# A change to a kernel

A Trainium2 kernel in Tile. Each change is traced through the code before it is run; then its result is given, and at the end why.

## The inputs

From the reference program:

~~~python
D_MODEL = 1024
BATCH = 1
SEQ = 256
DEPTH = 2
CONV_WIDTH = 512
CONV_A_K = 3
N_HEADS = 8
HEAD_DIM = 64
ATTN_WIDTH = N_HEADS * HEAD_DIM
ROT_DIM = HEAD_DIM // 4
ROPE_THETA = 500000.0
MOBA_BLOCK = 256
MOBA_TOPK = 3
Q_CHUNK = 64
LRU_WIDTH = 512
LRU_BLOCKS = 8
LRU_BLOCK_DIM = LRU_WIDTH // LRU_BLOCKS
CONV_C_K = 4
LRU_C = 8.0
N_BRANCHES = 3
IN_COLS = 3 * CONV_WIDTH + 3 * ATTN_WIDTH + 2 * LRU_WIDTH + N_BRANCHES * D_MODEL
D_FF = 2816
N_EXPERTS = 8
TOP_K = 2
EXPERT_FF = 3584
EPS = 1e-6
NEG = -1e30
kernel_name = "hybrid_gated_conv_moba_rglru_moe"
_drawn_inputs = setup_inputs
def setup_inputs(seed: int = 0) -> dict:
    key = jax.random.key(seed)
    ks = iter(jax.random.split(key, 32))
    L = DEPTH
    n_dense = (DEPTH + 1) // 2
    n_moe = DEPTH // 2
    def nrm(shape, fan_in):
        return jax.random.normal(next(ks), shape, jnp.float32) * (fan_in ** -0.5)
    def gain(shape):
        return 1.0 + 0.02 * jax.random.normal(next(ks), shape, jnp.float32)
    def bias(shape):
        return 0.02 * jax.random.normal(next(ks), shape, jnp.float32)
    a0 = jax.random.uniform(next(ks), (L, LRU_WIDTH), jnp.float32, 0.9, 0.999)
    return {
        "x": jax.random.normal(next(ks), (BATCH, SEQ, D_MODEL), jnp.float32),
        "norm_mix": gain((L, D_MODEL)),
        "w_in": nrm((L, D_MODEL, IN_COLS), D_MODEL),
        "conv_a_w": nrm((L, CONV_A_K, CONV_WIDTH), CONV_A_K),
        "wo_a": nrm((L, CONV_WIDTH, D_MODEL), CONV_WIDTH),
        "q_norm": gain((L, HEAD_DIM)),
        "k_norm": gain((L, HEAD_DIM)),
        "wo_b": nrm((L, ATTN_WIDTH, D_MODEL), ATTN_WIDTH),
        "conv_c_w": nrm((L, CONV_C_K, LRU_WIDTH), CONV_C_K),
        "conv_c_b": bias((L, LRU_WIDTH)),
        "rg_w_r": nrm((L, LRU_BLOCKS, LRU_BLOCK_DIM, LRU_BLOCK_DIM), LRU_BLOCK_DIM),
        "rg_b_r": bias((L, LRU_WIDTH)),
        "rg_w_i": nrm((L, LRU_BLOCKS, LRU_BLOCK_DIM, LRU_BLOCK_DIM), LRU_BLOCK_DIM),
        "rg_b_i": bias((L, LRU_WIDTH)),
        "rg_lambda": jnp.log(a0 / (1.0 - a0)),
        "wo_c": nrm((L, LRU_WIDTH, D_MODEL), LRU_WIDTH),
        "w_o": nrm((L, D_MODEL, D_MODEL), D_MODEL),
        "norm_ffn": gain((L, D_MODEL)),
        "ffn_w_gate": nrm((n_dense, D_MODEL, D_FF), D_MODEL),
        "ffn_w_up": nrm((n_dense, D_MODEL, D_FF), D_MODEL),
        "ffn_w_down": nrm((n_dense, D_FF, D_MODEL), D_FF),
        "moe_router": nrm((n_moe, D_MODEL, N_EXPERTS), D_MODEL),
        "moe_w_gate": nrm((n_moe, N_EXPERTS, D_MODEL, EXPERT_FF), D_MODEL),
        "moe_w_up": nrm((n_moe, N_EXPERTS, D_MODEL, EXPERT_FF), D_MODEL),
        "moe_w_down": nrm((n_moe, N_EXPERTS, EXPERT_FF, D_MODEL), EXPERT_FF),
    }
def setup_inputs(seed=0):
    import zlib
    import numpy as np
    out = dict(_drawn_inputs(seed))
    spreads = {}
    factors = {'q_norm': 4.356, 'k_norm': 6.474, 'rg_b_r': 8.0, 'rg_b_i': 6.767}
    for name, (base, spread) in spreads.items():
        noise = np.random.default_rng([zlib.crc32(name.encode()), seed]).standard_normal(out[name].shape)
        drawn = base * np.exp(spread * noise) if base else spread * noise
        out[name] = __import__('jax').numpy.asarray(drawn.astype(out[name].dtype))
    for name, factor in factors.items():
        out[name] = (out[name] * factor).astype(out[name].dtype)
    return out
~~~

## The kernel

This version passes the check below. Parts that the changes do not touch are left out, as marked.

~~~python
from collections import deque
import numpy as np
import concourse.bass as bass
import concourse.tile as tile
from concourse import mybir
from concourse._compat import with_exitstack
F32 = mybir.dt.float32
FR = mybir.dt.float32r
I32 = mybir.dt.int32
AF = mybir.ActivationFunctionType
OP = mybir.AluOpType
AX = mybir.AxisListType
PSUM = bass.MemoryType.PSUM
P = 128
D = 1024
KT = 8
S = 256
L = 2
NH = 8
NE = 8
F1 = 2816
FT1 = F1 // P
F2 = 3584
NC2 = F2 // 512
EPS = 1e-6
CAP = 128
RAWS = 4
K_ID, K_SUT, K_IOTA, K_MASK = 0, 128, 256, 384
K_COS = 640
K_SIN = 896
K_HSEL = 1152
K_TRI = 1154
K_N = 1218
Q_NM = 0
Q_NF = 16
Q_CA = 32
Q_CC = 56
Q_CB = 88
Q_BR = 96
Q_BI = 104
Q_LAM = 112
Q_QK = 120
Q_RT = 128
Q_N = 192
SWAP = list(range(8, 16)) + list(range(8)) + list(range(16, 32))
XA, BA, CA, QQ, KK, VV, XC, GC, GATE = range(9)
def _b(ap, pos, shape):
    return ap.unsqueeze(pos).to_broadcast(shape)
@with_exitstack
def trunk(ctx, tc, xt, cst, par, rgw, w_in, w_br, w_o, f_gu, f_d, m_g, m_u, m_d, out):
    nc = tc.nc
    dve, act, pe = nc.vector, nc.scalar, nc.tensor
    const = ctx.enter_context(tc.tile_pool(name="const", bufs=1))
    state = ctx.enter_context(tc.tile_pool(name="state", bufs=1))
    raws = ctx.enter_context(tc.tile_pool(name="raws", bufs=3))
    parts = ctx.enter_context(tc.tile_pool(name="parts", bufs=3))
    acts = ctx.enter_context(tc.tile_pool(name="acts", bufs=2))
    xT = state.tile([P, KT, S], F32, name="xT")
    par_t = const.tile([P, Q_N], F32, name="par_t")
    cst_t = const.tile([P, K_N], F32, name="cst_t")
    ones = const.tile([P, P], F32, name="ones")
    nc.gpsimd.memset(ones, 1.0)
    act.dma_start(par_t, par)
    for j in range(4):
# ... lines 65 to 75 left out
    eps_t = const.tile([P, 1], F32, name="eps_t")
    dve.memset(eps_t, EPS)
    sp2 = const.tile([P, 8], F32, name="sp2")
    sp4 = const.tile([P, 8], F32, name="sp4")
    hb = const.tile([P, 16], F32, name="hb")
    def softplus_consts():
        lam = par_t[:, Q_LAM:Q_LAM + 8]
        dve.tensor_scalar(hb, par_t[:, Q_BR:Q_BR + 16], 0.5, None, OP.mult)
        t = [const.tile([P, 8], F32, name=f"spt{i}") for i in range(5)]
        a, e, s, q, w = t
        dve.tensor_scalar(a, lam, -1.0, None, OP.mult)
        dve.tensor_tensor(a, a, lam, OP.max)
        act.activation(e, a, AF.Exp, scale=-1.0)
        dve.tensor_scalar(s, e, 2.0, None, OP.add)
        dve.reciprocal(s, s)
        dve.tensor_tensor(s, s, e, OP.mult)
        dve.tensor_tensor(q, s, s, OP.mult)
        dve.memset(w, 1.0 / 15)
        for n in (13, 11, 9, 7, 5, 3, 1):
            dve.tensor_tensor(w, w, q, OP.mult)
            dve.tensor_scalar(w, w, 1.0 / n, None, OP.add)
        dve.tensor_tensor(w, w, s, OP.mult)
        dve.tensor_scalar(a, lam, -1.0, 0.0, OP.mult, OP.max)
        dve.tensor_scalar(w, w, 2.0, None, OP.mult)
        dve.tensor_tensor(w, w, a, OP.add)
        dve.tensor_scalar(sp2, w, -2.0, None, OP.mult)
        dve.tensor_scalar(sp4, w, -4.0, None, OP.mult)
    U = 1024
    def load(src, n, pieces=1):
        raw = raws.tile([P, 4096], F32, tag="raw", name="raw")
        step = n // pieces
        for i in range(pieces):
            nc.sync.dma_start(raw[:, i * step:(i + 1) * step], src[:, i * step:(i + 1) * step])
        return raw
    def split(raw, o, n):
        hi = parts.tile([P, U], FR, tag="whi", name="whi")
        lo = parts.tile([P, U], FR, tag="wlo", name="wlo")
        r = raw[:, o:o + n]
        act.copy(hi[:, :n], r)
        dve.tensor_tensor(lo[:, :n], r, hi[:, :n].bitcast(F32), OP.subtract)
        return hi, lo
    def mm3(ps, wh, wl, xh, xl, first, last):
        pe.matmul(ps, wh, xh, start=first, stop=False)
        pe.matmul(ps, wh, xl, start=False, stop=False)
        pe.matmul(ps, wl, xh, start=False, stop=last)
    def split_act(hi, lo, src, scale=None):
        if scale is None:
            act.copy(hi, src)
            dve.tensor_tensor(lo, src, hi.bitcast(F32), OP.subtract)
        else:
            act.activation(hi, src, AF.Copy, scale=scale)
            dve.scalar_tensor_tensor(lo, src, scale, hi.bitcast(F32), OP.mult, OP.subtract)
    psums = []
    def bank(tag, bufs, name):
        return psums[-1].tile([P, 512], F32, tag=tag, bufs=bufs, name=name)
    def bank2(tag, bufs, name):
        return bank(tag, bufs, name).rearrange("p (a b) -> p a b", a=2)
    class Flow:
        def __init__(self):
            self.next = None
            self.queue = deque()
        def push(self, *fs):
            self.queue.extend(fs)
        def flush(self, n=None):
            while self.queue and (n is None or n > 0):
                self.queue.popleft()()
                n = None if n is None else n - 1
        def until(self, mark):
            while mark not in done:
                self.queue.popleft()()
        def step(self, prep, mm, fill=1):
            cur, self.next = self.next, (prep(), mm, fill)
            if cur is not None:
                cur[1](cur[0])
                self.flush(cur[2])
        def end(self):
            cur, self.next = self.next, None
            if cur is not None:
                cur[1](cur[0])
                self.flush(cur[2])
    flow = Flow()
    done = set()
    def blocks(src, nk, xs, evac, pieces=1, fill=1):
        st = {}
        def prep(i):
            def f():
                if i == 0:
                    st["raw"] = load(src, nk * 512, pieces)
                return split(st["raw"], i * U, U)
            return f
        def mm(i):
            def f(w):
                xh, xl = xs()
                hi, lo = w
                n = U // (nk * P)
                for b in range(n):
                    blk_ = i * n + b
                    if blk_ % 2 == 0:
                        st["ps"] = bank2("mm", 4, "ps_mm")
                    for k in range(nk):
                        o = (b * nk + k) * P
                        mm3(st["ps"][:, blk_ % 2], hi[:, o:o + P], lo[:, o:o + P], xh[:, k], xl[:, k], k == 0, k == nk - 1)
                    if blk_ % 2 == 1:
                        evac(blk_ // 2, st["ps"])
            return f
        for i in range(nk * 512 // U):
            flow.step(prep(i), mm(i), fill)
    class Norm:
        def __init__(self, col):
            self.g = par_t[:, col:col + KT]
            self.xh = acts.tile([P, KT, S], FR, tag="hh", name="xgh")
            self.xl = acts.tile([P, KT, S], FR, tag="hl", name="xgl")
            self.ps = bank("sm", 3, "ps_st")
        def pair(self, j):
            for k in (2 * j, 2 * j + 1):
                split_act(self.xh[:, k], self.xl[:, k], xT[:, k], self.g[:, k:k + 1])
            sq = acts.tile([P, 2, S], F32, tag="sq", bufs=2, name="sq")
            act.activation(sq, xT[:, 2 * j:2 * j + 2], AF.Square)
            def sums():
                for b in range(2):
                    pe.matmul(self.ps[:, :S], ones, sq[:, b], start=j + b == 0, stop=j == 3 and b == 1)
            flow.push(sums)
        def finish(self):
            rstd = acts.tile([P, S], F32, tag="rstd", name="rstd")
            act.activation(rstd, self.ps[:, :S], AF.Sqrt, bias=eps_t, scale=1.0 / D)
            dve.reciprocal(rstd, rstd)
            self._rb = _b(rstd, 1, [P, 2, S])
            done.add(id(self))
        @property
        def rb(self):
            flow.until(id(self))
            return self._rb
        def raw_parts(self):
            return self.xh, self.xl
        def parts(self):
            return self.hh, self.hl
        def normed(self):
            def one(j):
                def f():
                    if j == 0:
                        self.hh = acts.tile([P, KT, S], FR, tag="hh", name="nh")
                        self.hl = acts.tile([P, KT, S], FR, tag="hl", name="nl")
                    t = acts.tile([P, 2, S], F32, tag="sq", bufs=2, name="xr")
                    dve.tensor_tensor(t, xT[:, 2 * j:2 * j + 2], self.rb, OP.mult)
                    for b in range(2):
                        k = 2 * j + b
                        split_act(self.hh[:, k], self.hl[:, k], t[:, b], self.g[:, k:k + 1])
                return f
            return [one(j) for j in range(4)]
    class Norms:
        def __init__(self, col):
            self.col = col
        def pair(self, j):
            if j == 0:
                self.norm = Norm(self.col)
            self.norm.pair(j)
            if j == 3:
                flow.push(self.norm.finish)
    def mixer(l, norm, mp):
        def t2(name, bufs=2, dt=F32):
            return mp.tile([P, 2, S], dt, tag=name, bufs=bufs, name=name)
        rg_t = mp.tile([P, 2, 4, P], F32, tag="rg", name="rg")
        act.dma_start(rg_t, rgw[l])
        xcp = mp.tile([P, 4, S + 3], F32, tag="xcp", name="xcp")
        nc.gpsimd.memset(xcp[:, :, 0:3], 0.0)
        xcv = [t2("xcv") for _ in range(2)]
        gl = [t2("gl") for _ in range(2)]
        ccw = par_t[:, Q_CC + 16 * l:Q_CC + 16 * l + 16].rearrange("p (k b) -> p k b", k=4)
        ccb = par_t[:, Q_CB + 4 * l:Q_CB + 4 * l + 4]
        def ev_xc(j, ps):
            dve.tensor_tensor(xcp[:, 2 * j:2 * j + 2, 3:S + 3], ps, norm.rb, OP.mult)
            def conv():
                for b in range(2):
                    f = 2 * j + b
                    o = xcv[j][:, b]
                    act.activation(o, xcp[:, f, 3:S + 3], AF.Identity, bias=ccb[:, f:f + 1], scale=ccw[:, 3, f:f + 1])
                    for k in range(3):
                        dve.scalar_tensor_tensor(o, xcp[:, f, k:k + S], ccw[:, k, f:f + 1], o, OP.mult, OP.add)
            flow.push(conv)
        def ev_gc(j, ps):
            g = gl[j]
            dve.tensor_tensor(g, ps, norm.rb, OP.mult)
            def gelu():
                w = t2("gw", 1)
                act.activation(w, g, AF.Square, scale=0.044715 ** 0.5)
                dve.scalar_tensor_tensor(w, w, 1.0, g, OP.add, OP.mult)
                act.activation(w, w, AF.Tanh, scale=0.7978845608028654)
                dve.scalar_tensor_tensor(g, w, 1.0, g, OP.add, OP.mult)
            flow.push(gelu)
        ch = mp.tile([P, 4, S], FR, tag="brh", bufs=2, name="ch")
        cl = mp.tile([P, 4, S], FR, tag="brl", bufs=2, name="cl")
        def recur(j):
            st = {}
            def gates():
                z = [bank2("sm", 3, "ps_z") for _ in range(2)]
                tr, ti = t2("l1", 1), t2("l2", 1)
                for i, t in ((0, tr), (1, ti)):
                    for b in range(2):
                        pe.matmul(z[i][:, b], rg_t[:, i, 2 * j + b], xcv[j][:, b], start=True, stop=True)
                    for b in range(2):
                        c = 8 * i + 4 * l + 2 * j + b
                        act.activation(t[:, b], z[i][:, b], AF.Tanh, bias=hb[:, c:c + 1], scale=0.5)
                st.update(tr=tr, ti=ti)
            def decay():
                tr, ti = st["tr"], st["ti"]
                a, w = t2("l3", 1), t2("l4", 1)
                for b in range(2):
                    f = 4 * l + 2 * j + b
                    act.activation(a[:, b], tr[:, b], AF.Exp, bias=sp4[:, f:f + 1], scale=sp4[:, f:f + 1])
                    act.activation(tr[:, b], tr[:, b], AF.Tanh, bias=sp2[:, f:f + 1], scale=sp2[:, f:f + 1])
                dve.scalar_tensor_tensor(w, a, 1.0, tr, OP.add, OP.mult)
                dve.tensor_scalar(w, w, 0.0, None, OP.min)
                dve.tensor_scalar(a, w, 1.0, None, OP.add)
                dve.scalar_tensor_tensor(w, a, 1.0, w, OP.add, OP.mult)
                dve.scalar_tensor_tensor(ti, ti, 1.0, xcv[j], OP.add, OP.mult)
                act.activation(w, w, AF.Sqrt, scale=-1.0)
                st.update(a=a, w=w)
            def scan():
                a, w, ti, tr = st["a"], st["w"], st["ti"], st["tr"]
                dve.tensor_tensor(ti, ti, w, OP.mult)
                for b in range(2):
                    dve.tensor_tensor_scan(tr[:, b], a[:, b], ti[:, b], 0.0, op0=OP.mult, op1=OP.add)
                dve.scalar_tensor_tensor(ti, gl[j], 0.25, tr, OP.mult, OP.mult)
                split_act(ch[:, 2 * j:2 * j + 2], cl[:, 2 * j:2 * j + 2], ti)
                if j == 1:
                    done.add(f"c{l}")
            return [gates, decay, scan]
        cv = {}
# ... lines 304 to 306 left out
        def ev_qk(i):
            gain = par_t[:, Q_QK + 4 * l + 2 * i:Q_QK + 4 * l + 2 * i + 2]
            def ev(j, ps):
                sh = t2("sh", 1)
                sq = t2("sq2", 1)
                r = mp.tile([P, 2, S], F32, tag=f"qk{i}{j}", name=f"qk{i}{j}")
                act.activation(sq, ps, AF.Square)
                dve.stream_shuffle(sh, ps, SWAP)
                dve.scalar_tensor_tensor(r, ps, gain[:, 0:1], _b(cosT, 1, [P, 2, S]), OP.mult, OP.mult)
                def sums():
                    for b in range(2):
                        for tt in range(2):
                            f = 2 * j + b
                            pe.matmul(ps_s[:, i, tt, 2 * f:2 * f + 2], sq[:, b, tt * P:tt * P + P], hsel, start=True, stop=True)
                flow.push(sums)
                dve.scalar_tensor_tensor(sh, sh, gain[:, 1:2], _b(sinT, 1, [P, 2, S]), OP.mult, OP.mult)
                dve.tensor_tensor(r, r, sh, OP.add)
                qk[i][j] = r
            return ev
        rqk = mp.tile([P, 2, 2, 8], F32, tag="rqk", name="rqk")
        rq = rqk[:, 0]
        def qk_stats():
            act.activation(rqk, ps_s, AF.Sqrt, bias=eps_t)
            dve.reciprocal(rqk, rqk)
            kx = mp.tile([P, 2, 8, 64], F32, tag="xcp", name="kx")
            for t in range(2):
                act.copy(kx[:, t], _b(rqk[:, 1, t], 2, [P, 8, 64]))
            cv["kx"] = kx
        def k_scale(j):
            def f():
                pk = bank2("sm", 3, "ps_k")
                for b in range(2):
                    f_ = 2 * j + b
                    for t in range(2):
                        w = cv["kx"][:, t, 2 * f_:2 * f_ + 2].rearrange("p h d -> p (h d)")
                        pe.matmul(pk[:, b, t * P:t * P + P], w, ident, start=True, stop=True)
                dve.tensor_tensor(qk[1][j], qk[1][j], pk, OP.mult)
            return f
        v = mp.tile([P, 2, 512], F32, tag="v", name="v")
        def values():
            st = {}
            def prep(i):
                def f():
                    if i == 0:
                        st["raw"] = load(w_in[l, VV], 4096)
                        st["ps"] = [bank("mm", 4, "ps_v") for _ in range(2)]
                    return split(st["raw"], i * U, U)
                return f
            def mm(i):
                def f(w):
                    hi, lo = w
                    hh, hl = norm.parts()
                    for t in range(2):
                        ts = slice(t * P, t * P + P)
                        for k in (2 * i, 2 * i + 1):
                            o = (k % 2) * 512
                            pe.matmul(st["ps"][t], hh[:, k, ts], hi[:, o:o + 512], start=k == 0, stop=False)
                            pe.matmul(st["ps"][t], hh[:, k, ts], lo[:, o:o + 512], start=False, stop=False)
                            pe.matmul(st["ps"][t], hl[:, k, ts], hi[:, o:o + 512], start=False, stop=k == KT - 1)
                    if i == 3:
                        for t in range(2):
                            act.copy(v[:, t], st["ps"][t])
                return f
            for i in range(4):
                flow.step(prep(i), mm(i))
        def ev_xa(j, ps):
            if j == 0:
                cv["xa"] = [t2("xcv") for _ in range(2)]
                cv["ua"] = mp.tile([P, 4, S + 2], F32, tag="xcp", name="ua")
                nc.gpsimd.memset(cv["ua"][:, :, 0:2], 0.0)
                cv["ah"] = mp.tile([P, 4, S], FR, tag="brh", bufs=2, name="ah")
                cv["al"] = mp.tile([P, 4, S], FR, tag="brl", bufs=2, name="al")
            act.copy(cv["xa"][j], ps)
        caw = par_t[:, Q_CA + 12 * l:Q_CA + 12 * l + 12].rearrange("p (k b) -> p k b", k=3)
        def ev_ca(j, ps):
            ua, xa = cv["ua"], cv["xa"]
            dve.tensor_tensor(ua[:, 2 * j:2 * j + 2, 2:S + 2], xa[j], ps, OP.mult)
            for b in range(2):
                f = 2 * j + b
                o = xa[j][:, b]
                act.activation(o, ua[:, f, 2:S + 2], AF.Copy, scale=caw[:, 2, f:f + 1])
                for k in range(2):
                    dve.scalar_tensor_tensor(o, ua[:, f, k:k + S], caw[:, k, f:f + 1], o, OP.mult, OP.add)
        def ev_ba(j, ps):
            w = t2("gw", 1)
            dve.tensor_tensor(w, cv["xa"][j], ps, OP.mult)
            split_act(cv["ah"][:, 2 * j:2 * j + 2], cv["al"][:, 2 * j:2 * j + 2], w)
        bo = {}
        def head(h):
# ... lines 396 to 398 left out
            def scores():
                if h == 0:
                    bo["h"] = mp.tile([P, 4, S], FR, tag="brh", bufs=2, name="bh")
                    bo["l"] = mp.tile([P, 4, S], FR, tag="brl", bufs=2, name="bl")
# ... lines 403 to 406 left out
                sm = mp.tile([P, 384], F32, tag="sm", bufs=2, name="sm")
                mx = mp.tile([P, 6], F32, tag="mx", bufs=4, name="mx")
# ... lines 409 to 420 left out
            def turn():
                pt = bank("sm", 3, "ps_pt")
                for i in range(3):
                    pe.transpose(pt[:, i * P:i * P + P], st["sm"][:, i * P:i * P + P], ident)
                st["pT"] = mp.tile([P, 384], F32, tag="pT", bufs=2, name="pT")
                act.copy(st["pT"], pt[:, 0:384])
            def values():
                if h % 2 == 0:
                    bo["ps"] = bank("sm", 3, "ps_o")
                po, pT = bo["ps"], st["pT"]
                v0, v1 = v[:, 0, h * 64:h * 64 + 64], v[:, 1, h * 64:h * 64 + 64]
                pe.matmul(po[pb, 0:128], v0, pT[:, 0:128], start=True, stop=True)
                pe.matmul(po[pb, 128:256], v0, pT[:, 128:256], start=True, stop=False)
                pe.matmul(po[pb, 128:256], v1, pT[:, 256:384], start=False, stop=True)
                if h % 2 == 1:
                    split_act(bo["h"][:, f], bo["l"][:, f], po[:, 0:256])
                if h == NH - 1:
                    done.add(f"b{l}")
            return scores, turn, values
        mg = mp.tile([P, KT, S], F32, tag="mg", name="mg")
        mo = {}
        def branch(i, n, ys, mark=None):
            sig = {}
            for hf in range(2):
                def ev_g(j, ps):
                    t = t2("gt", 3)
                    act.activation(t, ps, AF.Tanh, scale=0.5)
                    sig[j] = t
                def ev_y(j, ps, hf=hf):
# ... lines 450 to 456 left out
                    if n == 2:
                        if q == 0:
                            mo["h"] = acts.tile([P, KT, S], FR, tag="hh", name="mh")
                            mo["l"] = acts.tile([P, KT, S], FR, tag="hl", name="ml")
# ... lines 461 to 488 left out
    def mix_out(l, ms, after):
        for hf in range(2):
            def ev_o(j, ps, hf=hf):
                q = 4 * hf + 2 * j
                dve.tensor_tensor(xT[:, q:q + 2], xT[:, q:q + 2], ps, OP.add)
                after(q // 2)
            blocks(w_o[l, hf], KT, ms, ev_o)
        flow.end()
    def ffn(norm, after, fp):
        th = fp.tile([P, FT1, S], FR, name="th")
        tl = fp.tile([P, FT1, S], FR, name="tl")
        flow.push(*norm.normed())
        hold = {}
        def ev(c, late):
            def f(j, ps):
                if j == 0:
                    s = fp.tile([P, 2, S], F32, tag="s", bufs=2, name="s")
                    if not late:
                        dve.tensor_tensor(s, ps, norm.rb, OP.mult)
                        act.activation(s, s, AF.Silu)
                    else:
                        act.activation(s, ps, AF.Silu)
                    hold["s"] = s
                else:
                    s = hold["s"]
                    if not late:
                        dve.tensor_tensor(s, s, norm.rb, OP.mult)
                    dve.tensor_tensor(s, s, ps, OP.mult)
                    split_act(th[:, 2 * c:2 * c + 2], tl[:, 2 * c:2 * c + 2], s)
            return f
        for c in range(F1 // 256):
            late = c > 1
            blocks(f_gu[c], KT, norm.parts if late else norm.raw_parts, ev(c, late))
        for m in range(KT):
            st = {}
            tiles = [(o, min(8, FT1 - o)) for o in range(0, FT1, 8)]
            def prep(i, m=m, st=st):
                def f():
                    if i == 0:
                        st["raw"] = load(f_d[m], FT1 * P)
                    return split(st["raw"], tiles[i][0] * P, tiles[i][1] * P)
                return f
            def mm(i, m=m, st=st):
                def f(w):
                    hi, lo = w
                    if i == 0:
                        st["ps"] = bank("mm", 4, "ps_d")
                    for n in range(tiles[i][1]):
                        k = tiles[i][0] + n
                        mm3(st["ps"][:, :S], hi[:, n * P:n * P + P], lo[:, n * P:n * P + P], th[:, k], tl[:, k],
                            k == 0, k == FT1 - 1)
                    if i == 2:
                        dve.tensor_tensor(xT[:, m], xT[:, m], st["ps"][:, :S], OP.add)
                        if m % 2 == 1:
                            after(m // 2)
                return f
            for i in range(3):
                flow.step(prep(i), mm(i))
        flow.end()
    class Moe:
        def __init__(self, ep):
            self.ep = ep
            self.n_raw = 0
            self.g = par_t[:, Q_NF + 8:Q_NF + 16]
        def tile(self, shape, name, dt=F32, bufs=1, tag=None):
            return self.ep.tile(shape, dt, tag=tag or name, bufs=bufs, name=name)
        def pair(self, j):
            if j == 0:
                self.xg = self.tile([P, KT, S], "xg", tag="xh")
                self.h2h = acts.tile([P, 2, D], FR, tag="hh", name="h2h")
                self.h2l = acts.tile([P, 2, D], FR, tag="hl", name="h2l")
                self.ps_l = [bank("sm", 3, "ps_l") for _ in range(2)]
                self.ps_v = [bank(t, b, "ps_v") for t, b in (("sm", 3), ("at", 1))]
            sq = acts.tile([P, 2, S], F32, tag="sq", bufs=2, name="sq")
            act.activation(sq, xT[:, 2 * j:2 * j + 2], AF.Square)
            for k in (2 * j, 2 * j + 1):
                dve.tensor_scalar(self.xg[:, k], xT[:, k], self.g[:, k:k + 1], None, OP.mult)
            def sums():
                for b in range(2):
                    k = 2 * j + b
                    for t in range(2):
                        ts = slice(t * P, t * P + P)
                        pe.matmul(self.ps_l[t][:, 0:8], self.xg[:, k, ts], router[:, k], start=k == 0, stop=k == KT - 1)
                        pe.matmul(self.ps_v[t][:, 0:1], sq[:, b, ts], ones[:, 0:1], start=k == 0, stop=k == KT - 1)
            def turn():
                ps = bank2("mm", 4, "ps_tr")
                for t in range(2):
                    for b in range(2):
                        pe.transpose(ps[:, t, b * P:b * P + P], self.xg[:, 2 * j + b, t * P:t * P + P], ident)
                c = slice(256 * j, 256 * j + 256)
                split_act(self.h2h[:, :, c], self.h2l[:, :, c], ps)
            flow.push(sums, turn)
        def route(self):
            T = self.tile
            lg = T([P, 2, 8], "lg")
            for t in range(2):
                dve.tensor_copy(lg[:, t], self.ps_l[t][:, 0:8])
            gt, eq, sel = T([P, 2, 8, 8], "gt"), T([P, 2, 8, 8], "eq"), T([P, 2, 8], "sel")
            la, lb = _b(lg, 2, [P, 2, 8, 8]), _b(lg, 3, [P, 2, 8, 8])
            dve.tensor_tensor(gt, la, lb, OP.is_gt)
            dve.tensor_tensor(eq, la, lb, OP.is_equal)
            dve.tensor_tensor(eq, eq, _b(tri, 1, [P, 2, 8, 8]), OP.mult)
            dve.tensor_tensor(gt, gt, eq, OP.add)
            dve.tensor_reduce(sel, gt, AX.X, OP.add)
            dve.tensor_scalar(sel, sel, 1.5, None, OP.is_lt)
            ps_r = bank("at", 1, "ps_r")
            pe.matmul(ps_r[:, 0:8], sut, sel[:, 0], start=True, stop=True)
            pe.matmul(ps_r[:, 8:16], sut, sel[:, 1], start=True, stop=False)
            pe.matmul(ps_r[:, 8:16], ones, sel[:, 0], start=False, stop=True)
            self.rk = T([P, 2, 8], "rk")
            dve.scalar_tensor_tensor(self.rk, ps_r[:, 0:16].rearrange("p (t e) -> p t e", t=2), 1.0, sel, OP.add, OP.mult)
            self.lg, self.sel, self.ps_r = lg, sel, ps_r
        def weigh(self):
            T = self.tile
            lg, sel, ps_r = self.lg, self.sel, self.ps_r
            rt = T([P, 2], "rt")
            for t in range(2):
                act.activation(rt[:, t:t + 1], self.ps_v[t][:, 0:1], AF.Sqrt, bias=eps_t, scale=1.0 / D)
            dve.reciprocal(rt, rt)
            pe.matmul(ps_r[:, 16:24], ones, sel[:, 0], start=True, stop=False)
            pe.matmul(ps_r[:, 16:24], ones, sel[:, 1], start=False, stop=True)
            cmax, self.cint = T([P, 1], "cmax"), T([P, 1], "cint", I32)
            dve.tensor_reduce(cmax, ps_r[:, 16:24], AX.X, OP.max)
            dve.tensor_copy(self.cint, cmax)
            cf, m1 = T([P, 2, 8], "cf"), T([P, 2], "m1")
            dve.tensor_tensor(lg, lg, _b(rt, 2, [P, 2, 8]), OP.mult)
            dve.tensor_reduce(m1, lg, AX.X, OP.max)
            dve.tensor_tensor(cf, lg, _b(m1, 2, [P, 2, 8]), OP.subtract)
            act.activation(cf, cf, AF.Exp)
            dve.tensor_tensor(cf, cf, sel, OP.mult)
            dve.tensor_reduce(m1, cf, AX.X, OP.add)
            dve.reciprocal(m1, m1)
            dve.tensor_tensor(cf, cf, _b(m1, 2, [P, 2, 8]), OP.mult)
            self.rt, self.cf = rt, cf
        def start_acc(self):
            self.acc = self.tile([P, 2, D], "acc")
            for t in range(2):
                for q in range(2):
                    ps = bank("sm", 2, "ps_tr")
                    for i in range(4):
                        pe.transpose(ps[:, i * P:i * P + P], xT[:, 4 * q + i, t * P:t * P + P], ident)
                    act.copy(self.acc[:, t, 512 * q:512 * q + 512], ps)
        def gather(self, p, rk):
            oh = self.tile([P, 2, 2, P], "oh", FR, bufs=2)
# ... lines 633 to 635 left out
            if p % 2 == 0:
                xh = acts.tile([P, KT, 2, P], FR, tag="hh", name="xh")
                xl = acts.tile([P, KT, 2, P], FR, tag="hl", name="xl")
            else:
                xh = self.tile([P, KT, 2, P], "xh", FR)
                xl = self.tile([P, KT, 2, P], "xl", FR)
            fs = []
            for f in range(KT):
                def one(f=f):
                    ps = bank2("sm", 2, "ps_x")
                    for i, src in ((0, self.h2h), (1, self.h2l)):
                        for t in range(2):
                            pe.matmul(ps[:, i], src[:, t, f * P:f * P + P], oh[:, t].rearrange("p e s -> p (e s)"),
                                      start=t == 0, stop=t == 1)
                    act.copy(xh[:, f].rearrange("p e s -> p (e s)"), ps[:, 0])
                    dve.tensor_copy(xl[:, f].rearrange("p e s -> p (e s)"), ps[:, 1])
                fs.append(one)
            return xh, xl, oh, fs
        def slot_rstd(self, p, oh):
            ps = bank("sm", 2, "ps_rs")
            for e in range(2):
                for t in range(2):
                    pe.matmul(ps[:, e:e + 1], oh[:, t, e].bitcast(F32), self.rt[:, t:t + 1], start=t == 0, stop=t == 1)
            rs = self.tile([P, 2], "rs", bufs=2)
            dve.tensor_copy(rs, ps[:, 0:2])
            return rs
        def coefs(self, e, rk):
            cc = self.tile([P, 2, P], "cc")
            for t in range(2):
                dve.tensor_scalar(cc[:, t], iota, rk[:, t, e:e + 1], self.cf[:, t, e:e + 1], OP.is_equal, OP.mult)
            ps = bank("sm", 2, "ps_c")
            for t in range(2):
                pe.transpose(ps[:, t * P:t * P + P], cc[:, t], ident)
            ct = self.tile([P, S], "ct", bufs=2)
            act.copy(ct, ps[:, 0:S])
            return ct
        def raw(self, src):
            r = self.n_raw % RAWS
            self.n_raw += 1
            raw = (raws if r < 3 else self.ep).tile([P, 4096], F32, tag="raw", bufs=3 if r < 3 else RAWS - 3, name="raw")
            nc.sync.dma_start(raw, src)
            return raw
        def experts(self, rk, first):
            st = {}
            def gate_up(e, c, i):
                tiles = []
                src = (m_g, m_u)[i]
                hold = {}
                def prep(n):
                    def f():
                        if n == 0:
                            hold["raw"] = self.raw(src[e, c])
                        return split(hold["raw"], n * U, U)
                    return f
                def mm(n):
                    def f(w):
                        hi, lo = w
                        xh, xl = st["x", e // 2][:2]
                        if n == 0:
                            hold["ps"] = bank("gu", 4, "ps_gu")
                        ps = hold["ps"]
                        for k in (2 * n, 2 * n + 1):
                            o = (k % 2) * 512
                            pe.matmul(ps, xh[:, k, e % 2], hi[:, o:o + 512], start=k == 0, stop=False)
                            pe.matmul(ps, xh[:, k, e % 2], lo[:, o:o + 512], start=False, stop=False)
                            pe.matmul(ps, xl[:, k, e % 2], hi[:, o:o + 512], start=False, stop=k == KT - 1)
                        if n == 3:
                            rs = st["rs", e // 2][:, e % 2:e % 2 + 1]
                            if i == 0:
                                s = self.tile([P, 512], "s", bufs=2)
                                act.activation(s, ps, AF.Silu, scale=rs)
                                st["s", e, c] = s
                            else:
                                s = st["s", e, c]
                                dve.scalar_tensor_tensor(s, ps, rs, s, OP.mult, OP.mult)
                    return f
                for n in range(4):
                    flow.step(prep(n), mm(n))
            def turn(e, c):
                s = st["s", e, c]
                ps = bank("sm", 2, "ps_tt")
                for i in range(4):
                    pe.transpose(ps[:, i * P:i * P + P], s[:, i * P:i * P + P], ident)
                th = self.tile([P, 512], "th", FR, bufs=2)
                tl = self.tile([P, 512], "tl", FR, bufs=2)
                split_act(th, tl, ps)
                st["t", e, c] = th, tl
            def down(e, c):
                hold = {}
                def prep(n):
                    def f():
                        if n == 0:
                            hold["raw"] = self.raw(m_d[e, c])
                        return split(hold["raw"], n * U, U)
                    return f
                def mm(n):
                    def f(w):
                        hi, lo = w
                        if c == 0 and n == 0:
                            st["y", e] = [bank("y", 2, "ps_y") for _ in range(2)]
                        th, tl = st["t", e, c]
                        ts = slice(n * P, n * P + P)
                        for q in range(2):
                            a, z = c == 0 and n == 0, c == NC2 - 1 and n == 3
                            os, y = slice(q * 512, q * 512 + 512), st["y", e][q]
                            pe.matmul(y, th[:, ts], hi[:, os], start=a, stop=False)
                            pe.matmul(y, th[:, ts], lo[:, os], start=False, stop=False)
                            pe.matmul(y, tl[:, ts], hi[:, os], start=False, stop=z)
                        if c == NC2 - 1 and n == 3:
                            y = self.tile([P, D], "y")
                            for q in range(2):
                                act.copy(y[:, q * 512:q * 512 + 512], st["y", e][q])
                            st["ys", e] = y
                    return f
                for n in range(4):
                    flow.step(prep(n), mm(n))
            def combine(e, q, t):
                def f():
                    ps = bank("sm", 2, "ps_cb")
                    pe.matmul(ps, st["ct", e][:, t * P:t * P + P], st["ys", e][:, q * 512:q * 512 + 512], start=True, stop=True)
                    a = self.acc[:, t, q * 512:q * 512 + 512]
                    dve.tensor_tensor(a, a, ps, OP.add)
                return f
            def begin(p):
                def f():
                    xh, xl, oh, fs = self.gather(p, rk)
                    st["x", p] = xh, xl, oh
                    flow.queue.extendleft(reversed(fs + [lambda: st.__setitem__(("rs", p), self.slot_rstd(p, oh))]))
                return f
            seq = [(e, c) for e in range(NE) for c in range(NC2)]
            begin(0)()
            if first:
                fs = [flow.queue.popleft() for _ in range(KT)]
                for f in fs:
                    f()
                self.weigh()
                flow.push(self.start_acc)
                flow.flush(1)
            else:
                flow.flush()
            for n, (e, c) in enumerate(seq):
                gate_up(e, c, 0)
                if n:
                    turn(*seq[n - 1])
                gate_up(e, c, 1)
                if n:
                    down(*seq[n - 1])
                    if c == 0:
                        flow.push(*[combine(e - 1, q, t) for q in range(2) for t in range(2)])
                if c == 2:
                    flow.push(lambda e=e: st.__setitem__(("ct", e), self.coefs(e, rk)))
                if c == 3 and e % 2 == 1 and e + 1 < NE:
                    flow.push(begin(e // 2 + 1))
            turn(*seq[-1])
            down(*seq[-1])
            flow.end()
            flow.flush()
            for q in range(2):
                for t in range(2):
                    combine(NE - 1, q, t)()
    with tc.tile_pool(name="psA", bufs=1, space=PSUM) as ps:
        psums.append(ps)
        norm = Norm(Q_NM)
        for j in range(4):
            norm.pair(j)
        flow.push(norm.finish)
        with tc.tile_pool(name="mix0", bufs=1) as pool:
            ms = mixer(0, norm, pool)
        nxt = Norms(Q_NF)
        mix_out(0, ms, nxt.pair)
        norm = nxt.norm
        nxt = Norms(Q_NM + 8)
        with tc.tile_pool(name="ffn", bufs=1) as pool:
            ffn(norm, nxt.pair, pool)
        with tc.tile_pool(name="mix1", bufs=1) as pool:
            ms = mixer(1, nxt.norm, pool)
        ep = ctx.enter_context(tc.tile_pool(name="moe", bufs=1))
        m = Moe(ep)
        mix_out(1, ms, m.pair)
        flow.flush()
        m.route()
    with tc.tile_pool(name="psB", bufs=1, space=PSUM) as ps:
        psums.append(ps)
        m.experts(m.rk, True)
        def store():
            for t in range(2):
                for q in range(2):
                    c = slice(512 * q, 512 * q + 512)
                    nc.sync.dma_start(out[t * P:t * P + P, c], m.acc[:, t, c])
        store()
        rk2 = m.tile([P, 2, 8], "rk2")
        dve.tensor_scalar(rk2, m.rk, float(-CAP), None, OP.add)
        most = nc.values_load(m.cint[0:1, 0:1], min_val=0, max_val=S)
        with tc.If(most > CAP):
            m.experts(rk2, False)
            store()
def _consts():
# ... lines 833 to 852 left out
def _feat(a, n):
    a = np.asarray(a)
    a = a.reshape(a.shape[:-1] + (n, P))
    return np.moveaxis(a, -1, 0).reshape(P, -1)
def _layout(i):
# ... lines 858 to 861 left out
    for l in range(L):
        for g in (i["q_norm"][l], i["k_norm"][l]):
            qk += [np.tile(g, 2), np.tile(g[partner], 2)]
    par = np.concatenate([
        _feat(i["norm_mix"], 8), _feat(i["norm_ffn"], 8), _feat(i["conv_a_w"], 4), _feat(i["conv_c_w"], 4),
        _feat(i["conv_c_b"], 4), _feat(i["rg_b_r"], 4), _feat(i["rg_b_i"], 4), _feat(i["rg_lambda"], 4),
        np.stack(qk, 1), i["moe_router"][0].reshape(KT, P, NE).transpose(1, 0, 2).reshape(P, 64)], 1)
    rg = np.zeros((L, P, 2, 4, P), np.float32)
    for n, w in enumerate((i["rg_w_r"], i["rg_w_i"])):
# ... lines 871 to 873 left out
    def cols(w, width):
        k, n = w.shape[-2:]
        w = w.reshape(w.shape[:-2] + (k // P, P, n // width, width))
        m = w.ndim
        return w.transpose(tuple(range(m - 4)) + (m - 2, m - 3, m - 4, m - 1))
    def fixed(w):
        c = cols(w, P)
        s = c.shape
        c = c.reshape(s[:-4] + (s[-4] // 4, 4) + s[-3:])
        c = np.moveaxis(c, -4, -3)
        return c.reshape(c.shape[:-3] + (-1,))
# ... lines 885 to 890 left out
    f_d = cols(i["ffn_w_down"][0], P).reshape(KT, P, FT1 * P)
    m_g, m_u = (cols(i[n][0], 512).reshape(NE, NC2, P, 4096) for n in ("moe_w_gate", "moe_w_up"))
    m_d = i["moe_w_down"][0].reshape(NE, NC2, 4, P, D).transpose(0, 1, 3, 2, 4).reshape(NE, NC2, P, 4096)
    xt = i["x"][0].T.reshape(KT, P, S).transpose(1, 0, 2)
    a = dict(xt=xt, cst=_consts(), par=par, rgw=rg, w_in=w_in, w_br=w_br, w_o=w_o, f_gu=f_gu, f_d=f_d, m_g=m_g, m_u=m_u, m_d=m_d)
    return {k: np.ascontiguousarray(v) for k, v in a.items()}
def kernel(**inputs):
    import concourse.bacc as bacc
    from concourse.bass_utils import run_bass_kernel_spmd
    arrays = {f"in_{k}": v for k, v in _layout(inputs).items()}
    nc = bacc.Bacc("TRN2", target_bir_lowering=False, num_devices=1)
    args = [nc.dram_tensor(k, a.shape, mybir.dt.from_np(a.dtype), kind="ExternalInput").ap() for k, a in arrays.items()]
    args.append(nc.dram_tensor("out_0_dram", (S, D), F32, kind="ExternalOutput").ap())
    with tile.TileContext(nc) as tc:
        trunk(tc, *args)
    r = run_bass_kernel_spmd(nc, [arrays], core_ids=[0])
    return r.results[0]["out_0_dram"].reshape(1, S, D)
~~~

## The check

Each version is built for the chip and then run in the instruction-level simulator with its race detector on. The run must end, and the outputs must be finite and agree with the reference within bounds. A version can fail by a data race, a semaphore race, a deadlock, NaN or inf, wrong values, a read of memory that it has not written, or a refusal by the build. The simulator fills memory that was never written with NaN and refuses most reads of bytes that still belong to an earlier tile. Tile gives a tile its slot at its first write; tiles of one tag take their slots in the order in which the code first writes them, while other ready work may be reordered; a deadlock over slots is found when the kernel is built.

## Change 1, to the kernel above

~~~diff
--- before.py
+++ after.py
@@ -25,6 +25,7 @@
 EPS = 1e-6
 CAP = 128
 RAWS = 4
+AHEAD = 2
 K_ID, K_SUT, K_IOTA, K_MASK = 0, 128, 256, 384
 K_COS = 640
 K_SIN = 896
@@ -132,10 +133,18 @@
         return bank(tag, bufs, name).rearrange("p (a b) -> p a b", a=2)
     class Flow:
         def __init__(self):
-            self.next = None
+            self.ahead = deque()
             self.queue = deque()
+            self.lag = []
         def push(self, *fs):
             self.queue.extend(fs)
+        def soon(self, *fs):
+            self.lag.extend(fs)
+        def settle(self):
+            while self.lag:
+                lag, self.lag = self.lag, []
+                for f in lag:
+                    f()
         def flush(self, n=None):
             while self.queue and (n is None or n > 0):
                 self.queue.popleft()()
@@ -144,15 +153,19 @@
             while mark not in done:
                 self.queue.popleft()()
         def step(self, prep, mm, fill=1):
-            cur, self.next = self.next, (prep(), mm, fill)
-            if cur is not None:
-                cur[1](cur[0])
-                self.flush(cur[2])
+            self.ahead.append((prep(), mm, fill))
+            if len(self.ahead) > AHEAD:
+                self.run()
+        def run(self):
+            w, mm, fill = self.ahead.popleft()
+            lag, self.lag = self.lag, []
+            mm(w)
+            for f in lag:
+                f()
+            self.flush(fill)
         def end(self):
-            cur, self.next = self.next, None
-            if cur is not None:
-                cur[1](cur[0])
-                self.flush(cur[2])
+            while self.ahead:
+                self.run()
     flow = Flow()
     done = set()
     def blocks(src, nk, xs, evac, pieces=1, fill=1):
@@ -194,16 +207,14 @@
             def sums():
                 for b in range(2):
                     pe.matmul(self.ps[:, :S], ones, sq[:, b], start=j + b == 0, stop=j == 3 and b == 1)
-            flow.push(sums)
+            flow.soon(sums)
         def finish(self):
             rstd = acts.tile([P, S], F32, tag="rstd", name="rstd")
             act.activation(rstd, self.ps[:, :S], AF.Sqrt, bias=eps_t, scale=1.0 / D)
             dve.reciprocal(rstd, rstd)
             self._rb = _b(rstd, 1, [P, 2, S])
-            done.add(id(self))
         @property
         def rb(self):
-            flow.until(id(self))
             return self._rb
         def raw_parts(self):
             return self.xh, self.xl
@@ -230,7 +241,7 @@
                 self.norm = Norm(self.col)
             self.norm.pair(j)
             if j == 3:
-                flow.push(self.norm.finish)
+                flow.soon(self.norm.finish)
     def mixer(l, norm, mp):
         def t2(name, bufs=2, dt=F32):
             return mp.tile([P, 2, S], dt, tag=name, bufs=bufs, name=name)
@@ -318,7 +329,7 @@
                         for tt in range(2):
                             f = 2 * j + b
                             pe.matmul(ps_s[:, i, tt, 2 * f:2 * f + 2], sq[:, b, tt * P:tt * P + P], hsel, start=True, stop=True)
-                flow.push(sums)
+                flow.soon(sums)
                 dve.scalar_tensor_tensor(sh, sh, gain[:, 1:2], _b(sinT, 1, [P, 2, S]), OP.mult, OP.mult)
                 dve.tensor_tensor(r, r, sh, OP.add)
                 qk[i][j] = r
@@ -577,12 +588,14 @@
                         pe.transpose(ps[:, t, b * P:b * P + P], self.xg[:, 2 * j + b, t * P:t * P + P], ident)
                 c = slice(256 * j, 256 * j + 256)
                 split_act(self.h2h[:, :, c], self.h2l[:, :, c], ps)
-            flow.push(sums, turn)
+            flow.soon(sums, turn)
         def route(self):
             T = self.tile
-            lg = T([P, 2, 8], "lg")
+            lg, self.rt = T([P, 2, 8], "lg"), T([P, 2], "rt")
             for t in range(2):
                 dve.tensor_copy(lg[:, t], self.ps_l[t][:, 0:8])
+            for t in range(2):
+                dve.tensor_copy(self.rt[:, t:t + 1], self.ps_v[t][:, 0:1])
             gt, eq, sel = T([P, 2, 8, 8], "gt"), T([P, 2, 8, 8], "eq"), T([P, 2, 8], "sel")
             la, lb = _b(lg, 2, [P, 2, 8, 8]), _b(lg, 3, [P, 2, 8, 8])
             dve.tensor_tensor(gt, la, lb, OP.is_gt)
@@ -597,19 +610,18 @@
             pe.matmul(ps_r[:, 8:16], ones, sel[:, 0], start=False, stop=True)
             self.rk = T([P, 2, 8], "rk")
             dve.scalar_tensor_tensor(self.rk, ps_r[:, 0:16].rearrange("p (t e) -> p t e", t=2), 1.0, sel, OP.add, OP.mult)
-            self.lg, self.sel, self.ps_r = lg, sel, ps_r
+            pe.matmul(ps_r[:, 16:24], ones, sel[:, 0], start=True, stop=False)
+            pe.matmul(ps_r[:, 16:24], ones, sel[:, 1], start=False, stop=True)
+            self.cmax = T([P, 1], "cmax")
+            dve.tensor_reduce(self.cmax, ps_r[:, 16:24], AX.X, OP.max)
+            self.lg, self.sel = lg, sel
         def weigh(self):
             T = self.tile
-            lg, sel, ps_r = self.lg, self.sel, self.ps_r
-            rt = T([P, 2], "rt")
-            for t in range(2):
-                act.activation(rt[:, t:t + 1], self.ps_v[t][:, 0:1], AF.Sqrt, bias=eps_t, scale=1.0 / D)
+            lg, sel, rt = self.lg, self.sel, self.rt
+            act.activation(rt, rt, AF.Sqrt, bias=eps_t, scale=1.0 / D)
             dve.reciprocal(rt, rt)
-            pe.matmul(ps_r[:, 16:24], ones, sel[:, 0], start=True, stop=False)
-            pe.matmul(ps_r[:, 16:24], ones, sel[:, 1], start=False, stop=True)
-            cmax, self.cint = T([P, 1], "cmax"), T([P, 1], "cint", I32)
-            dve.tensor_reduce(cmax, ps_r[:, 16:24], AX.X, OP.max)
-            dve.tensor_copy(self.cint, cmax)
+            self.cint = T([P, 1], "cint", I32)
+            dve.tensor_copy(self.cint, self.cmax)
             cf, m1 = T([P, 2, 8], "cf"), T([P, 2], "m1")
             dve.tensor_tensor(lg, lg, _b(rt, 2, [P, 2, 8]), OP.mult)
             dve.tensor_reduce(m1, lg, AX.X, OP.max)
@@ -619,7 +631,7 @@
             dve.tensor_reduce(m1, cf, AX.X, OP.add)
             dve.reciprocal(m1, m1)
             dve.tensor_tensor(cf, cf, _b(m1, 2, [P, 2, 8]), OP.mult)
-            self.rt, self.cf = rt, cf
+            self.cf = cf
         def start_acc(self):
             self.acc = self.tile([P, 2, D], "acc")
             for t in range(2):
@@ -746,6 +758,7 @@
                             for q in range(2):
                                 act.copy(y[:, q * 512:q * 512 + 512], st["y", e][q])
                             st["ys", e] = y
+                            flow.push(*[combine(e, q, t) for q in range(2) for t in range(2)])
                     return f
                 for n in range(4):
                     flow.step(prep(n), mm(n))
@@ -780,8 +793,6 @@
                 gate_up(e, c, 1)
                 if n:
                     down(*seq[n - 1])
-                    if c == 0:
-                        flow.push(*[combine(e - 1, q, t) for q in range(2) for t in range(2)])
                 if c == 2:
                     flow.push(lambda e=e: st.__setitem__(("ct", e), self.coefs(e, rk)))
                 if c == 3 and e % 2 == 1 and e + 1 < NE:
@@ -790,15 +801,13 @@
             down(*seq[-1])
             flow.end()
             flow.flush()
-            for q in range(2):
-                for t in range(2):
-                    combine(NE - 1, q, t)()
     with tc.tile_pool(name="psA", bufs=1, space=PSUM) as ps:
         psums.append(ps)
         norm = Norm(Q_NM)
         for j in range(4):
             norm.pair(j)
-        flow.push(norm.finish)
+            flow.settle()
+        norm.finish()
         with tc.tile_pool(name="mix0", bufs=1) as pool:
             ms = mixer(0, norm, pool)
         nxt = Norms(Q_NF)
@@ -812,6 +821,7 @@
         ep = ctx.enter_context(tc.tile_pool(name="moe", bufs=1))
         m = Moe(ep)
         mix_out(1, ms, m.pair)
+        flow.settle()
         flow.flush()
         m.route()
     with tc.tile_pool(name="psB", bufs=1, space=PSUM) as ps:
@@ -901,7 +911,7 @@
     nc = bacc.Bacc("TRN2", target_bir_lowering=False, num_devices=1)
     args = [nc.dram_tensor(k, a.shape, mybir.dt.from_np(a.dtype), kind="ExternalInput").ap() for k, a in arrays.items()]
     args.append(nc.dram_tensor("out_0_dram", (S, D), F32, kind="ExternalOutput").ap())
-    with tile.TileContext(nc) as tc:
+    with tile.TileContext(nc) as tc, tc.manual_schedule():
         trunk(tc, *args)
     r = run_bass_kernel_spmd(nc, [arrays], core_ids=[0])
     return r.results[0]["out_0_dram"].reshape(1, S, D)
~~~

### Trace

1. The hunks, in order:
   - `AHEAD = 2` is a new constant.
   - `Flow` replaces `next` with the deque `ahead` and gains `lag`, `soon`, `settle` and `run`. This touches tags `whi`, `wlo`, `raw` and the order of all matmuls and evacuations.
   - `Norm.pair` sends `sums` through `soon` (tag `sq`, a `sm` bank). `finish` no longer marks `done`, and `rb` no longer runs the queue. `Norms` uses `soon(finish)`.
   - `ev_qk` sends `sums` through `soon` (tag `sq2`, `ps_s`).
   - `Moe.pair` sends `sums, turn` through `soon`.
   - `route` copies `ps_v` into `rt` and takes the count matmuls into `ps_r[:, 16:24]` and `cmax`. `weigh` uses those SBUF tiles.
   - The four `combine` closures are pushed in `down`; the two old sites go.
   - The first norm settles per pair and finishes directly. `flow.settle()` comes before the flush ahead of `route`.
   - `tc.manual_schedule()` wraps the trace.

2. Are three `whi`/`wlo` slots enough? `self.ahead.append((prep(), mm, fill))` runs before the length test. Steps 0 and 1 split into slots 0 and 1; step 2 splits into slot 2, the length is 3 > 2, and `run` emits mm(0). Step 3 then splits into slot 0, whose readers have already been emitted. In the middle, prep(i+3) always follows mm(i). `end` drains the last two with no new prep. Three live pairs meet `bufs=3` exactly.

3. Raw tiles: a load occurs at prep 0, and its four splits are emitted in preps 0 to 3, before any later load. The expert path with `RAWS = 4` also emits every reader of an old raw tile before the new DMA. The matmuls never read raw tiles, so the deeper lookahead holds no extra raw slot.

4. Does a norm's `rb` exist before use, now that `until` is gone? In `mix_out(0)` the last evacuation is in the last mm. `run` takes the lag before `mm(w)`, so pair 3's `sums` and `finish` are still in `lag` after `flow.end()`. In `ffn`, steps 0 and 1 only prepare; step 2 runs mm(0), with KT=8 and one block per unit, so `blk_` is 0 and nothing evacuates. The lag then emits `sums`, then `finish`, and only afterwards does `flush(1)` call `one(0)`, which reads `rb`. Unit 1 makes the first evacuation. `_rb` is set by then. The same count serves the printed `blocks` form at the start of mixer 1, whose call order is left out.

5. Does the first norm exhaust `sq`, which has two slots? Each `norm.pair(j)` is followed by `flow.settle()`, so `sq` j is read by its `ones` matmuls before `sq` j+2 is written. `norm.finish()` comes after all eight matmuls. In `mix_out`, pairs are four units apart and their sums come one run later.

6. Under a fixed order, a tile could never start if its first write precedes the old occupant's last reader on the same engine, or a reader that waits for work behind that write. For the `hh` slots: the gates' `nh` is live until the last gate block ends and `mh` until `mix_out` ends; `flow.end()` in `mixer` runs all branch units before the first `ev_o`, so the new `xgh` finds `nh` finished. In `ffn`, `nh` takes the slot of the finished `mh` while `xgh` serves c = 0 and 1. Late blocks start at run 8; the four `normed` closures take runs 0 to 3. The later Norm in `after(0)` starts after the gate/up reads. This tag stays within two.

7. The `at` bank has one slot. `ps_v[1]` occupies it until read, and `ps_r` is written next. The old reader sat in `weigh`, after `ps_r`'s first matmul. Now `dve.tensor_copy(self.rt[:, t:t + 1], self.ps_v[t][:, 0:1])` precedes `bank("at", 1, "ps_r")`, which releases the bank in time. VectorE may read PSUM, and the tile is F32.

8. In `ps_r`, do the `start=True` matmuls at columns 16:24 destroy ranks? The Trainium skill's PSUM page says the flag clears bits over the bank, not data. The 8:16 group has already stopped, and `rk` is read before the new group in program order. The count group has no other group open beside it, and `cmax` reads it before psA closes.

9. `weigh`: `rt` holds the raw square sums, then takes Sqrt with `eps_t` in place and the reciprocal. `self.rt` is the same tile, and `slot_rstd` is emitted by `flush(1)` after `weigh`. `cint` is a copy of `cmax`, before `values_load`. All names have writers.

10. Moe pair 3: `sums, turn` stay in `lag` after `end`; `flow.settle()` emits them before `route` reads `ps_l` and `ps_v`. `ps_l` twice and `ps_v[0]` fill three `sm` banks, while `turn` uses `mm`. No printed closure asks for `sm` in that span.

11. Does `turn(e, c)` in `experts` find `s`? `gate_up(n,0)` adds four units, more than the two pending, so both `gate_up(n-1,1)` and `down(n-2)` have run. At the end, `down(*seq[n-1])` has pushed the last gate/up units out before `turn(*seq[-1])`. The next `s` is written during `gate_up(n,1)`, after `turn(n-1)`; `th` and `tl` alternate behind finished readers.

12. Combine: the last `down` unit of e writes `y`, sets `st["ys", e]`, then pushes four closures. `ct` e was queued at c == 2, long before. They drain over the next four runs, against 84 units until the next `y`. For e = 7, `end` makes the push and `flow.flush()` finishes before `store`. `start_acc` leaves the queue after the first run, so `acc` is written first. Each sum is added once. `ps_y` of e+1 begins after e's copies, in FIFO order.

13. Gathers: `begin` is queued at (e odd, c = 3), and its nine closures drain within about one 12-unit iteration, before (e+1, 0) needs `x` and `rs`. Expert slots `hh` and `xh` alternate, with `h2h` kept in the second `hh` slot.

14. Mixer: for KT blocks the evacuations are in units 1 and 3. With one pending unit before and two now, unit 3 is pending either way and unit 2 has none, so the set of deferred evacuations at a block boundary is unchanged. For four-tile blocks both units evacuate, so one more `ev_y` is deferred. The bodies and pushes around `branch` are left out, so the exact place of `qk_stats`, the heads and the final drain cannot be formed. The printed `sq2` reader comes one run after its evacuation, well ahead of the next in that tag.

15. Weighing: no printed place yields a fault. The riskiest access is the single `at` bank passing from `ps_v[1]` to `ps_r` in fixed order, closed by the `self.rt` copy in `route`. The slot hand-overs of `xcv`, `xcp` and `brh` in the omitted mixer lines leave a residual chance of a slot deadlock. The forecast is that the run ends with matching values.

Verdict before the run: it passes the check (chance of passing: 77 in 100).

### Result

The version passed the check.

## Why change 1 passed

A near version deadlocked:

~~~text
DeadlockException: Deadlock detected!
Tile sq2_699 (needed by I-701, InstActivation from kernel.py::315) is waiting for a slot of tag 'sq2' (without tag= or offset=, a tile's tag is its name) of pool 'mix0' (bufs=1); all of that tag's slots are held by sq2_610.
Tile raw_1043 (needed by I-1044, InstDMACopy from kernel.py::109) is waiting for a slot of tag 'raw' (without tag= or offset=, a tile's tag is its name) of pool 'raws' (bufs=3); all of that tag's slots are held by raw_712, raw_847, raw_961.
If the tiles on a line above must be live at the same time, raise bufs= for their tag or give some of them another tag.
[cut]
~~~

From that version to this one (the hunks that bear on the fault; 8 others are left out):

~~~diff
--- before.py
+++ after.py
@@ -136,6 +136,14 @@
             self.ahead = deque()
             self.queue = deque()
+            self.lag = []
         def push(self, *fs):
             self.queue.extend(fs)
+        def soon(self, *fs):
+            self.lag.extend(fs)
+        def settle(self):
+            while self.lag:
+                lag, self.lag = self.lag, []
+                for f in lag:
+                    f()
         def flush(self, n=None):
             while self.queue and (n is None or n > 0):
@@ -151,5 +159,8 @@
         def run(self):
             w, mm, fill = self.ahead.popleft()
+            lag, self.lag = self.lag, []
             mm(w)
+            for f in lag:
+                f()
             self.flush(fill)
         def end(self):
@@ -321,5 +330,5 @@
                             f = 2 * j + b
                             pe.matmul(ps_s[:, i, tt, 2 * f:2 * f + 2], sq[:, b, tt * P:tt * P + P], hsel, start=True, stop=True)
-                flow.push(sums)
+                flow.soon(sums)
                 dve.scalar_tensor_tensor(sh, sh, gain[:, 1:2], _b(sinT, 1, [P, 2, S]), OP.mult, OP.mult)
                 dve.tensor_tensor(r, r, sh, OP.add)
~~~

The weak place is `sq2`, written by `act.activation(sq, ps, AF.Square)` through `t2("sq2", 1)`: one slot, whose last reader is the `hsel` matmuls in `sums`. With `tc.manual_schedule()` the program order appears to stand, so that reader must be issued before the next Square.

A QK block has four units and evacuates in units 1 and 3. Here `flow.soon(sums)` puts the reader in `lag`; the next `run` takes `lag` before `mm(w)` and calls it after unit 2, so the slot is free before unit 3 evacuates.

The near version used `flow.push(sums)`. Each run pops one closure from the front, so `sums` waits behind any backlog. The message shows sq2_699, needed by I-701, waiting for a slot held by sq2_610. The `raw` line is likely a consequence: splits queued behind the blocked ScalarE instruction never free raw tiles. The rule, an old tile's last reader before the next first write when order is fixed and that reader is on the same engine or waits for work behind the write, comes from the message together with the code.

In the original kernel `push` was used too; there no manual schedule was set, so ready work could be reordered, which likely protected it. Whether `ps_v[1]`, holding the single `at` slot, would also have deadlocked the near version is not run.

On a chip. No chip run of this version is shown, and a pass in the simulator leaves that open.

The trace in hindsight. The deciding step is 14: "The printed `sq2` reader comes one run after its evacuation". It is right but brief, and never contrasts this with a backlog in `queue`; step 15 ranks the `at` bank first instead.

False, step 3: "its four splits are emitted in preps 0 to 3". That holds for eight-tile loads; `f_d` makes three splits and four-tile blocks two. False, step 5: "In `mix_out`, pairs are four units apart". `ev_o` runs in units 1 and 3 of each half, so they are two apart. Slightly off, step 12: the combines "drain over the next four runs". They are pushed inside `mm(w)`, and the same `run` then calls `self.flush(fill)`, so with an empty queue the first is called in that run and the others in the next three. All three conclusions survive.

Steps 6 and 14 rest partly on left-out `branch` and head lines; the pass settles the slot-deadlock doubt of step 15.

To carry over. When a kernel moves to a fixed schedule, check for each one-slot tag that the closure holding its last reader is issued before the next first write, counting the backlog of any first-in queue it waits in.
